# A change to a kernel

A Trainium2 kernel in raw Bass. Each change is traced through the code before it is run; then its result is given, and at the end why.

## The inputs

From the reference program:

~~~python
D_MODEL = 1024
BATCH = 1
SEQ = 256
DEPTH = 1
N_META = 16
EPS = 1e-6
MLA_HEADS = 8
Q_LORA = 384
KV_LORA = 256
QK_NOPE = 64
QK_ROPE = 32
V_DIM = 64
ROPE_BASE = 10000.0
Q_BLOCK = 128
LRU_WIDTH = D_MODEL
LRU_BLOCKS = 8
LRU_BW = LRU_WIDTH // LRU_BLOCKS
CONV_WIDTH = 4
LRU_C = 8.0
N_EXPERTS = 32
TOP_K = 4
D_FF = D_MODEL
SWIGLU_ALPHA = 1.702
SWIGLU_LIMIT = 7.0
EXPERT_BLOCK = 128
OFF_CQ = 0
OFF_CKV = OFF_CQ + Q_LORA
OFF_KR = OFF_CKV + KV_LORA
OFF_RX = OFF_KR + QK_ROPE
OFF_RG = OFF_RX + LRU_WIDTH
OFF_GATE = OFF_RG + LRU_WIDTH
D_IN = OFF_GATE + 2 * D_MODEL
kernel_name = 'hybrid_mla_rglru_moe_meta'
_drawn_inputs = setup_inputs
def setup_inputs(seed: int = 0) -> dict:
    key = jax.random.key(seed)
    ks = jax.random.split(key, 32)
    f32 = jnp.float32
    def nrm(k, shape, scale):
        return jax.random.normal(k, shape, f32) * scale
    def gain(k, shape):
        return 1.0 + 0.01 * jax.random.normal(k, shape, f32)
    L = DEPTH
    a0 = jax.random.uniform(ks[13], (L, LRU_WIDTH), f32, 0.9, 0.999)
    return {
        'x': nrm(ks[0], (BATCH, SEQ, D_MODEL), 1.0),
        'meta_tokens': nrm(ks[1], (N_META, D_MODEL), 1.0),
        'norm_mix_g': gain(ks[2], (L, D_MODEL)),
        'w_in': nrm(ks[3], (L, D_MODEL, D_IN), D_MODEL ** -0.5),
        'b_gate': nrm(ks[4], (L, 2 * D_MODEL), 0.02),
        'q_norm_g': gain(ks[5], (L, Q_LORA)),
        'w_uq': nrm(ks[6], (L, Q_LORA, MLA_HEADS * (QK_NOPE + QK_ROPE)), Q_LORA ** -0.5),
        'kv_norm_g': gain(ks[7], (L, KV_LORA)),
        'w_ukv': nrm(ks[8], (L, KV_LORA, MLA_HEADS * (QK_NOPE + V_DIM)), KV_LORA ** -0.5),
        'w_ao': nrm(ks[9], (L, MLA_HEADS * V_DIM, D_MODEL), (MLA_HEADS * V_DIM) ** -0.5),
        'conv_w': nrm(ks[10], (L, CONV_WIDTH, LRU_WIDTH), CONV_WIDTH ** -0.5),
        'conv_b': nrm(ks[11], (L, LRU_WIDTH), 0.02),
        'w_rg_a': nrm(ks[12], (L, LRU_BLOCKS, LRU_BW, LRU_BW), LRU_BW ** -0.5),
        'b_rg_a': nrm(ks[14], (L, LRU_WIDTH), 0.02),
        'w_rg_x': nrm(ks[15], (L, LRU_BLOCKS, LRU_BW, LRU_BW), LRU_BW ** -0.5),
        'b_rg_x': nrm(ks[16], (L, LRU_WIDTH), 0.02),
        'rg_lambda': jnp.log(a0) - jnp.log1p(-a0),
        'w_ro': nrm(ks[17], (L, LRU_WIDTH, D_MODEL), LRU_WIDTH ** -0.5),
        'w_out': nrm(ks[18], (L, D_MODEL, D_MODEL), D_MODEL ** -0.5),
        'norm_ffn_g': gain(ks[19], (L, D_MODEL)),
        'w_router': nrm(ks[20], (L, D_MODEL, N_EXPERTS), D_MODEL ** -0.5),
        'b_router': nrm(ks[21], (L, N_EXPERTS), 0.01),
        'w_up': nrm(ks[22], (L, N_EXPERTS, D_MODEL, 2 * D_FF), D_MODEL ** -0.5),
        'b_up': nrm(ks[23], (L, N_EXPERTS, 2 * D_FF), 0.02),
        'w_down': nrm(ks[24], (L, N_EXPERTS, D_FF, D_MODEL), D_FF ** -0.5),
        'b_down': nrm(ks[25], (L, N_EXPERTS, D_MODEL), 0.02),
        'norm_final_g': gain(ks[26], (D_MODEL,)),
    }
def setup_inputs(seed=0):
    import zlib
    import numpy as np
    out = dict(_drawn_inputs(seed))
    spreads = {}
    factors = {'b_gate': 3.245,
     'q_norm_g': 4.503,
     'kv_norm_g': 3.686,
     'b_rg_a': 33.802,
     'b_rg_x': 13.977,
     'b_up': 5.218,
     'b_down': 20.99,
     'norm_final_g': 176.431,
     'conv_b': 3.084,
     'norm_ffn_g': 3.097,
     'b_router': 4.33}
    for name, (base, spread) in spreads.items():
        noise = np.random.default_rng([zlib.crc32(name.encode()), seed]).standard_normal(out[name].shape)
        drawn = base * np.exp(spread * noise) if base else spread * noise
        out[name] = __import__('jax').numpy.asarray(drawn.astype(out[name].dtype))
    for name, factor in factors.items():
        out[name] = (out[name] * factor).astype(out[name].dtype)
    return out
~~~

## The kernel

This version passes the check below. Parts that the changes do not touch are left out, as marked.

~~~python
import math
from contextlib import ExitStack
import numpy as np
import concourse.bass as bass
from concourse import mybir
F32 = mybir.dt.float32
I32 = mybir.dt.int32
ALU = mybir.AluOpType
ACT = mybir.ActivationFunctionType
AX_X = mybir.AxisListType.X
P = 128
D = 1024
N_META = 16
SEQ = 256
T = SEQ + N_META
EPS = 1e-6
HEADS = 8
Q_LORA, KV_LORA = 384, 256
NOPE, ROPE, VD = 64, 32, 64
QD = NOPE + ROPE
# ... lines 21 to 23 left out
E = 32
TOP_K = 4
# ... lines 26 to 33 left out
KT = D // P
QT = Q_LORA // P
KVT = KV_LORA // P
TT = SEQ // P
SCALE = (NOPE + ROPE) ** -0.5
GELU_C = math.sqrt(2.0 / math.pi)
MASKED = -3.0e38
SLOTS = 16
SLOT = 2048
CAP = 64
BLOCKS = SEQ // CAP
UNROLL = 4
GROUPS = E // UNROLL
PER_EXPERT = 12
SPAN = 2
UNITS_E = PER_EXPERT // SPAN
NCOL = E * BLOCKS + UNROLL
# ... lines 51 to 58 left out
CA = {}
# ... lines 60 to 64 left out
CB = {}
_n = 0
for _name, _w in (("upper", 128), ("slot_id", 128), ("pick", NCOL), ("block_base", NCOL)):
    CB[_name] = (_n, _n + _w)
    _n += _w
NCB = _n
def constants():
    a = np.zeros((P, NCA), np.float32)
    a[:, slice(*CA["ident"])] = np.eye(P, dtype=np.float32)
    q, k = np.arange(P)[:, None], np.arange(P)[None, :]
    a[:, CA["mask"][0] + 144:CA["mask"][1]] = np.where(k <= q, 0.0, MASKED)
# ... lines 76 to 78 left out
    rot = np.zeros((ROPE, ROPE), np.float32)
    for r in range(half):
        rot[r + half, r] = -1.0
        rot[r, r + half] = 1.0
    a[NOPE:QD, slice(*CA["rot"])] = rot
    inv = (np.float32(ROPE_BASE) ** (-np.arange(0, ROPE, 2, dtype=np.float32) / np.float32(ROPE))).astype(np.float32)
    ang = np.arange(T, dtype=np.float32)[:, None] * inv[None, :]
    a[NOPE:QD, slice(*CA["cos"])] = np.tile(np.cos(ang).astype(np.float32).T, (2, 1))
# ... lines 87 to 93 stand in the diff
    return a, b
def mixer_loads():
    loads = [("in", 0, 256), ("in", 256, 256), ("in", 512, 160), ("in", OFF_RX, 256), ("in", OFF_RG, 256),
             ("uq", 0, 384), ("uq", 384, 384), ("ukv", 0, 1024), ("gates", 0, 2)]
    for p in range(1, 4):
        loads += [("in", OFF_RX + 256 * p, 256), ("in", OFF_RG + 256 * p, 256), ("gates", 2 * p, 2)]
    loads += [("in", OFF_GATE + D + 256 * p, 256) for p in range(4)]
# ... lines 101 to 108 left out
def load_width(kind, w):
    return {"in": KT * w, "ro": KT * w, "uq": QT * w, "ukv": KVT * w, "ao": 4 * w, "out": 2 * D, "gates": 4 * P}[kind]
def pack_mixer(g):
    packed = np.zeros((M0, P, SLOT), np.float32)
    for n, (kind, a, w) in enumerate(LOADS):
        if kind == "gates":
            both = np.stack([g["w_rg_a"][0, a:a + w], g["w_rg_x"][0, a:a + w]], axis=0)
# ... lines 116 to 122 left out
def layer(nc, x_in, xT_in, vec_in, ca_in, cb_in, w_mix,
          norm_ffn_g, w_router, b_router, w_exp, b_up, b_down, norm_final_g, out):
    with ExitStack() as ctx:
        def sb(name, shape, dt=F32):
            return ctx.enter_context(nc.sbuf_tensor(name, shape, dt))
        def sem(name):
            return ctx.enter_context(nc.semaphore(name))
# ... lines 130 to 134 left out
        SPARE = 32
        work = sb("work", [P, WORK])
        ps = ctx.enter_context(nc.psum_tensor("ps", [P, 8, 512], F32))
        at = [0]
        def view(n, start=None):
            a = at[0] if start is None else start
            if start is None:
                at[0] += n
            assert a + n <= WORK, (a, n)
            return work[:, a:a + n]
# ... lines 145 to 167 left out
        S = view(2 * 2 * T, gel_at + KT * SEQ + 256).rearrange("p (b h t) -> p b h t", b=2, h=2)
# ... lines 169 to 171 left out
        sqq = view(QT * SEQ, rg_at + 4 * D - 768).rearrange("p (k t) -> p k t", k=QT)
# ... lines 173 to 182 left out
        UNIT = SPAN * SLOT
        LATE = SPARE + 4 * UNIT
        xn2 = view(TT * D, LATE).rearrange("p (i d) -> p i d", i=TT)
        sqx = xn2
        gfin = xn2[:, 0, :]
        X = view(TT * D, LATE + 2048).rearrange("p (i d) -> p i d", i=TT)
        hg = view(512, LATE + 2048)
        hl = view(512, LATE + 2560)
        sg = view(512, LATE + 3072)
        actT = view(512, LATE + 3584).rearrange("p (j t) -> p j t", j=4)
# ... lines 193 to 216 stand in the diff
        slot_id = ca[:, late_ca + 528:late_ca + 656]
        pick_e = ca[:, late_ca + 656:late_ca + 656 + NCOL]
        flag_i = sb("flag_i", [1, 1], I32)
        def ring_unit(j):
            s = (M0 + SPAN * j) % SLOTS
            return ring[:, s:s + SPAN, :].rearrange("p s n -> p (s n)")
        def spare_unit(j):
            return view(UNIT, SPARE + UNIT * j)
# ... lines 225 to 229 left out
        PAIR += [view(2 * UNIT, SPARE), ring[:, (M0 + 12) % SLOTS:(M0 + 12) % SLOTS + 4, :].rearrange("p s n -> p (s n)"),
                 view(2 * UNIT, SPARE + 2 * UNIT)]
        junk = RING[1][:, 0:D]
        fin = RING[0][:, 0:TT * D].rearrange("p (i d) -> p i d", i=TT)
        ident = ca[:, slice(*CA["ident"])]
        ones = ca[:, slice(*CA["ones"])]
        maskc = ca[:, slice(*CA["mask"])]
        head = ca[:, slice(*CA["head"])]
        rotm = ca[NOPE:QD, slice(*CA["rot"])]
        cosT = ca[NOPE:QD, slice(*CA["cos"])]
        sinT = ca[NOPE:QD, slice(*CA["sin"])]
# ... lines 241 to 244 left out
        def col(n):
            a = sm_n[0]
            sm_n[0] += n
            assert sm_n[0] <= 160
            return small[:, a:a + n]
        hc2 = col(8)
        hc = col(8)
        nhc = col(8)
        hba = col(8)
        hbx = col(8)
        hbg = col(16)
        sp = col(32)
        dummy = col(1)
        epsc = col(1)
        mx = col(4)
        nmx = col(4)
# ... lines 261 to 270 stand in the diff
        ssh = col(4)
        rsf = col(2)
        slot_loaded = [sem(f"slot_loaded{s}") for s in range(SLOTS)]
        unit_loaded = [sem(f"unit{r}_loaded") for r in range(2 * UNITS_E)]
        pair_loaded = [sem(f"pair{q}_loaded") for q in range(UNITS_E)]
        weights_used = sem("weights_used")
        const_in, vec_in_s, x_in_s = (
            sem(n) for n in ("const_in", "vec_in_s", "x_in_s"))
        xT_in_s = [sem(f"xT_in{c}") for c in range(4)]
        moe_in, bdn_in, gfin_in = (
            sem(n) for n in ("moe_in", "bdn_in", "gfin_in"))
        dve_chain = sem("dve_chain")
        softplus_in, sp_exp, hc_ready, consts_set = (
            sem(n) for n in ("softplus_in", "sp_exp", "hc_ready", "consts_set"))
        xsq_act, xsq_dve, xsum_done, xstd_done, xn_ready = (
            sem(n) for n in ("xsq_act", "xsq_dve", "xsum_done", "xstd_done", "xn_ready"))
        rstd_ready, rstd_done, sel0_ready, logits_read = (
            sem(n) for n in ("rstd_ready", "rstd_done", "sel0_ready", "logits_read"))
        xs_read = sem("xs_read")
        proj_done, proj_read, lora_sq, lora_sum, lora_var = (
            sem(n) for n in ("proj_done", "proj_read", "lora_sq", "lora_sum", "lora_var"))
        lora_std, lora_ready, krot_done, qrot_done, rope_ready = (
            sem(n) for n in ("lora_std", "lora_ready", "krot_done", "qrot_done", "rope_ready"))
        scores_done, scores_read, rowmax_ready, exp_done, probs_ready = (
            sem(n) for n in ("scores_done", "scores_read", "rowmax_ready", "exp_done", "probs_ready"))
        probsT_done, probsT_ready, attn_done, attn_ready = (
            sem(n) for n in ("probsT_done", "probsT_ready", "attn_done", "attn_ready"))
        conv_ready, gelu_arg, gelu_tanh, gelu_free, lru_tanh = (
            sem(n) for n in ("conv_ready", "gelu_arg", "gelu_tanh", "gelu_free", "lru_tanh"))
        lru_arg, lru_sqrt, recurrence_done = (
            sem(n) for n in ("lru_arg", "lru_sqrt", "recurrence_done"))
        branch_done, branch_read, out_done, h_half, h_sumsq = (
            sem(n) for n in ("branch_done", "branch_read", "out_done", "h_half", "h_sumsq"))
        h_var, h_std, xn2_ready = (
# ... lines 305 to 312 stand in the diff
            sem(n) for n in ("gather_done", "xeT_ready", "seeded", "counts_read"))
        gpickT_done, gpickT_ready, hidden_read, glu_ready, sig_done = (
            sem(n) for n in ("gpickT_done", "gpickT_ready", "hidden_read", "glu_ready", "sig_done"))
        lin_ready, act_ready, actT_done, actT_ready, y_ready = (
            sem(n) for n in ("lin_ready", "act_ready", "actT_done", "actT_ready", "y_ready"))
        turn2_done, turn2_ready, y2_ready, last_scat = (
            sem(n) for n in ("turn2_done", "turn2_ready", "y2_ready", "last_scat"))
        f_sumsq, f_std, f_rs, gained, fin_dve, fin_act, out_stored = (
            sem(n) for n in ("f_sumsq", "f_std", "f_rs", "gained", "fin_dve", "fin_act", "out_stored"))
        more_done = sem("more_done")
# ... lines 323 to 342 left out
        def _(spe):
            for c in (0, 2):
                spe.dma_start(xT[:, 2 * c:2 * c + 2, :], xT_in[:, 2 * c:2 * c + 2, :]).then_inc(xT_in_s[c], 16)
            spe.dma_start(vec[:, :], vec_in[:, :]).then_inc(vec_in_s, 16)
            for n, (kind, a, w) in enumerate(LOADS):
                s = n % SLOTS
                if n >= SLOTS:
                    spe.wait_ge(weights_used, n - SLOTS + 1)
                used = load_width(kind, w)
                spe.dma_start(ring[:, s, 0:used], w_mix[n, :, 0:used]).then_inc(slot_loaded[s], 16)
                if n == 5:
                    for k in range(TT):
                        spe.dma_start(X[:, k, :], x_in[0, P * k:P * k + P, :]).then_inc(x_in_s, 16)
            def fetch(n, c):
                r = UNITS_E * (n % 2) + c
                spe.dma_start(RING[r], w_exp[n, c // 2, :, UNIT * (c % 2):UNIT * (c % 2) + UNIT]).then_inc(unit_loaded[r], 16)
            for c in range(6):
                spe.wait_ge(weights_used, M0 - SLOTS + SPAN * (c + 1))
                fetch(0, c)
            spe.wait_ge(proj_done, len(jobs))
            spe.wait_ge(attn_ready, NU)
            fetch(1, 0)
            fetch(1, 1)
            spe.wait_ge(branch_read, 16)
            fetch(1, 5)
# ... lines 368 to 374 stand in the diff
                spe.dma_start(RING[0][:, SLOT * h:SLOT * h + SLOT], w_exp[2, 0, :, SLOT * h:SLOT * h + SLOT])\
                   .then_inc(unit_loaded[0], 16)
            for n, c in [(2, c) for c in range(1, UNITS_E)] + [(3, c) for c in range(UNITS_E)]:
                spe.wait_ge(weights_used, M0 + PER_EXPERT * (n - 2) + SPAN * (c + 1))
                fetch(n, c)
            def fetch_pair(it, u, p):
                spe.dma_start(PAIR[3 * (u % 2) + p], w_exp[it * UNROLL + (u + 4), p, :, :])\
                   .then_inc(pair_loaded[3 * (u % 2) + p], 16)
            with spe.Fori(0, (E - 8) // UNROLL) as it:
                for u in range(UNROLL):
                    for p in range(3):
                        spe.wait_ge(weights_used, it * (UNROLL * PER_EXPERT) + (M0 + PER_EXPERT * (u + 2) + 4 * (p + 1)))
                        fetch_pair(it, u, p)
            for u in range(2):
                for p in range(3):
                    spe.wait_ge(weights_used, M0 + PER_EXPERT * (E - 6 + u) + 4 * (p + 1))
                    fetch_pair((E - 8) // UNROLL, u, p)
            for n, c in [(E - 2, c) for c in range(4)] + [(E - 1, c) for c in range(4)] + [(E - 2, 4), (E - 2, 5)]:
                spe.wait_ge(weights_used, M0 + PER_EXPERT * (n - 2) + SPAN * (c + 1))
                fetch(n, c)
            for t in range(4):
                spe.wait_ge(weights_used, M0 + PER_EXPERT * (E - 3) + KT + SPAN * (t // 2 + 1))
                spe.dma_start(RING[10 + t // 2][:, SLOT * (t % 2):SLOT * (t % 2) + SLOT],
                              w_exp[E - 1, 2, :, SLOT * t:SLOT * t + SLOT]).then_inc(slot_loaded[8 + t], 16)
            spe.wait_ge(flag_ready, 1)
            over = spe.value_load(flag_i[0:1, 0:1], min_val=0, max_val=1)
            with spe.If(over > 0):
                with spe.Fori(0, BLOCKS - 1) as j:
                    with spe.Fori(0, E) as e:
                        spe.wait_ge(weights_used, j * (E * PER_EXPERT) + e * PER_EXPERT + (M0 + E * PER_EXPERT))
# ... lines 405 to 407 left out
                spe.wait_ge(more_done, (BLOCKS - 1) * E + 1)
            spe.wait_ge(gather_done, E)
            spe.dma_start(gfin, norm_final_g.rearrange("(a d) -> a d", a=1).broadcast_to([P, D])).then_inc(gfin_in, 16)
            for i in range(TT):
                for c, ready in ((0, fin_dve), (1, fin_act)):
                    spe.wait_ge(ready, i + 1)
                    spe.dma_start(out[0, P * i:P * i + P, 512 * c:512 * c + 512], fin[:, i, 512 * c:512 * c + 512])\
                       .then_inc(out_stored, 16)
            spe.wait_ge(out_stored, 16 * 2 * TT)
        @block.tensor
        def _(pe):
# ... lines 419 to 644 left out
            for p in range(4):
                for i in (2 * p, 2 * p + 1):
                    project(("gr", i), OFF_GATE + D + P * i, P, N_META, T, last=(i % 2 == 1))
# ... lines 648 to 651 left out
            for g in range(2):
# ... lines 653 to 658 left out
                for i in range(4):
                    b = branch_begin()
                    for k in range(4):
                        ins = nc.tensor.matmul(ps[:, b, 0:SEQ], wv[:, k, P * i:P * i + P], oT[:, k, :],
                                               start=(k == 0), stop=(k == 3))
                        if k == 0:
# ... lines 665 to 685 stand in the diff
                for r in range(4):
                    n = load_at[("out", 2 * r)]
                    if i == 0:
                        wait_load(n)
                        if r == 3:
# ... lines 691 to 694 left out
                            ins = nc.tensor.matmul(ps[:, 2 * i + c, :], mT[:, 2 * r + k, P * i:P * i + P],
                                                   wv[:, k, 512 * c:512 * c + 512],
                                                   start=(r == 0 and k == 0), stop=(r == 3 and k == 1))
                            if i == 0 and k == 0 and c == 0:
                                settle(ins)
# ... lines 700 to 712 stand in the diff
                    nc.tensor.matmul(ps[CAP * c:CAP * c + CAP, b, :], sel[E * q:E * q + E, par, :],
                                     bup[E * q:E * q + E, :], start=True, stop=False)
# ... lines 715 to 727 stand in the diff
            nc.tensor.matmul(ps[:, 3, 0:E], ones, selm[:, 1, :], start=False, stop=True).then_inc(pos_done, 1)
            def gather(h):
                for j in range(4):
                    for i in range(TT):
                        ins = nc.tensor.matmul(ps[:, 3 - h, P * j:P * j + P], xn2[:, i, P * (4 * h + j):P * (4 * h + j) + P],
                                               pick[:, i, :, :], start=(i == 0), stop=(i == TT - 1))
                return ins
# ... lines 735 to 738 left out
            def scatter(i, rows, turned):
                for c in range(2):
                    ins = nc.tensor.matmul(ps[:, 4 + 2 * i + c, :], turned[CAP * c:CAP * c + CAP, i, :],
                                           rows[CAP * c:CAP * c + CAP, :], start=False, stop=True,
# ... lines 743 to 807 left out
            def odd(n, unit_of):
# ... lines 809 to 819 left out
                pe.wait_ge(pick_ready, n + 3)
                gather(0).then_inc(gather_done, 1)
                pe.wait_ge(gpickT_ready, n + 1)
                gather(1).then_inc(gather_done, 1)
                pe.wait_ge(hidden_read, n + 1)
                up_bias(0)
                pe.wait_ge(xeT_ready, n + 3)
# ... lines 827 to 843 stand in the diff
                        ins = nc.tensor.transpose(ps[:, 2, P * i:P * i + P], gate[:, i, 0:P], ident)
                    ins.then_inc(gateT_done, 1)
                if k == 6:
                    pe.wait_ge(y_ready, 1)
                    pe.wait_ge(bdn_in, 32)
                    for i in range(TT):
                        for c in range(2):
                            nc.tensor.matmul(ps[:, 4 + 2 * i + c, :], gpickT[CAP * c:CAP * c + E, i, :], y[CAP * c:CAP * c + E, :],
# ... lines 852 to 923 left out
            with pe.If(over > 0):
                with pe.Fori(0, BLOCKS - 1) as j:
                    with pe.Fori(0, E) as e:
# ... lines 927 to 930 left out
                        gather(1).then_inc(gather_done, 1)
# ... lines 932 to 945 left out
        def _(act):
# ... lines 947 to 951 left out
            for c in (0, 2):
                act.wait_ge(xT_in_s[c], 16)
                nc.scalar.activation(xsq[:, 2 * c:2 * c + 2, :], xT[:, 2 * c:2 * c + 2, :], ACT.Square).then_inc(xsq_act, 1)
            act.wait_ge(xsum_done, 1)
            nc.scalar.activation(rx_std, ps[:, 7, 0:T // 4], ACT.Sqrt, bias=epsc, scale=1.0 / D).then_inc(xstd_done, 1)
            act.wait_ge(softplus_in, 1)
            nc.scalar.activation(sp[:, 0:8], sp[:, 0:8], ACT.Exp, scale=-1.0).then_inc(sp_exp, 1)
# ... lines 959 to 1015 left out
            def attention_read(s):
                if s >= 2:
# ... lines 1018 to 1020 left out
                    nc.scalar.activation(oT[:, g, P * b:P * b + P], ps[:, 3, 0:P], ACT.Copy).then_inc(attn_ready, 1)
# ... lines 1022 to 1029 left out
            def attention_exp(s):
# ... lines 1031 to 1034 left out
                for c in range(2):
                    j = 2 * (s % 2) + c
                    ins = nc.scalar.activation(S[:, s % 2, c, 0:nk(b)], S[:, s % 2, c, 0:nk(b)], ACT.Exp, bias=nmx[:, j:j + 1],
                                               accum_out=sm[:, j:j + 1])
                ins.then_inc(exp_done, 1)
            def moe_loads(job):
# ... lines 1041 to 1044 left out
                if job == ("gr", 4):
                    act.dma_start(wr, w_router[0].rearrange("(k p) e -> p k e", p=P)).then_inc(moe_in, 16)
                if job == ("gr", 5):
                    act.dma_start(brt, b_router[0:1, :].broadcast_to([P, E])).then_inc(moe_in, 16)
                if job == ("gr", 6):
                    act.dma_start(upper, cb_in[:, slice(*CB["upper"])]).then_inc(moe_in, 16)
                if job == ("gr", 7):
                    act.dma_start(block_base, cb_in[:, slice(*CB["block_base"])]).then_inc(moe_in, 16)
                if job == ("ga", 0):
                    act.wait_ge(attn_ready, NU)
                    act.dma_start(gffn, norm_ffn_g[0:1, :].broadcast_to([P, D])).then_inc(moe_in, 16)
                if job == ("ga", 1):
                    act.dma_start(slot_id, cb_in[:, slice(*CB["slot_id"])]).then_inc(moe_in, 16)
                if job == ("ga", 2):
                    act.dma_start(pick_e, cb_in[:, slice(*CB["pick"])]).then_inc(moe_in, 16)
            def gelu(p):
                act.wait_ge(gelu_arg, p + 1)
                nc.scalar.activation(ug, ug, ACT.Tanh, scale=GELU_C).then_inc(gelu_tanh, 1)
            def decay(p):
# ... lines 1064 to 1066 left out
                for k in range(2):
                    i = 2 * p + k
                    nc.scalar.activation(av[:, k, :], tr[:, k, :], ACT.Exp, bias=hc[:, i:i + 1], scale=hc[:, i:i + 1])
                    nc.scalar.activation(th[:, k, :], tr[:, k, :], ACT.Tanh, bias=nhc[:, i:i + 1],
                                         scale=nhc[:, i:i + 1])
                    ins = nc.scalar.activation(tr[:, k, :], tr[:, k, :], ACT.Exp, bias=hc2[:, i:i + 1],
                                               scale=hc2[:, i:i + 1])
                ins.then_inc(lru_tanh, 1)
            def input_scale(p):
                act.wait_ge(lru_arg, p + 1)
                nc.scalar.activation(th, th, ACT.Sqrt, scale=0.25).then_inc(lru_sqrt, 1)
            for job in jobs:
                read(job)
                moe_loads(job)
                if job == ("rx", 1):
                    act.wait_ge(lora_var, 2)
                    nc.scalar.activation(rq, rq, ACT.Sqrt).then_inc(lora_std, 1)
                    nc.scalar.activation(rk, rk, ACT.Sqrt).then_inc(lora_std, 1)
# ... lines 1085 to 1087 left out
                    decay(job[1] // 2)
                    if job[1] > 1:
                        gelu(job[1] // 2)
                if job in step_after:
                    attention_read(step_after[job])
# ... lines 1093 to 1112 stand in the diff
                nc.scalar.activation(xeT[:, 4 * h:4 * h + 4, :], ps[:, 3 - h, :].rearrange("p (j t) -> p j t", j=4),
                                     ACT.Copy).then_inc(xeT_ready, 1)
            def read_route(turned, bank):
                return nc.scalar.activation(turned, ps[:, bank, 0:SEQ].rearrange("p (i t) -> p i t", i=TT), ACT.Copy)
            def read_act(n, turned, banks, o):
                for h in range(2):
                    act.wait_ge(actT_done, n * 2 + (h + 1))
                    nc.scalar.activation(turned[:, 2 * h:2 * h + 2, :],
# ... lines 1121 to 1134 stand in the diff
                act.wait_ge(glu_ready, n + 1)
                nc.scalar.activation(sg, hg, ACT.Sigmoid, scale=ALPHA).then_inc(sig_done, 1)
                act.wait_ge(gpickT_done, n + 1)
                read_route(gpickT, 2).then_inc(gpickT_ready, 1)
                read_act(n, actT, (3, 2), (0, 0))
                act.wait_ge(weights_used, n * PER_EXPERT + (M0 + PER_EXPERT))
                nc.scalar.activation(y, ps[:, 3, :], ACT.Copy).then_inc(y_ready, 1)
            def odd(n):
# ... lines 1143 to 1145 left out
                nc.scalar.activation(sg, hg, ACT.Sigmoid, scale=ALPHA).then_inc(sig_done, 1)
                for h in range(2):
                    act.wait_ge(gather_done, n + (h + 2))
                    read_gather(h)
                read_act(n, actT, (3, 2), (0, 0))
                act.wait_ge(weights_used, n * PER_EXPERT + (M0 + PER_EXPERT))
                nc.scalar.activation(y, ps[:, 3, :], ACT.Copy).then_inc(y_ready, 1)
# ... lines 1153 to 1162 left out
            nc.scalar.activation(sg, hg, ACT.Sigmoid, scale=ALPHA).then_inc(sig_done, 1)
# ... lines 1164 to 1167 left out
            nc.scalar.activation(sg, hg, ACT.Sigmoid, scale=ALPHA).then_inc(sig_done, 1)
# ... lines 1169 to 1172 left out
            nc.scalar.activation(y, ps[:, 3, :], ACT.Copy).then_inc(y_ready, 1)
            act.wait_ge(weights_used, M0 + E * PER_EXPERT)
            nc.scalar.activation(y2, ps[:, 1, :], ACT.Copy).then_inc(y2_ready, 1)
            with act.If(over > 0):
                with act.Fori(0, BLOCKS - 1) as j:
                    with act.Fori(0, E) as e:
                        n = j * E + e + E
                        act.wait_ge(gather_done, n + 1)
# ... lines 1181 to 1187 left out
                        nc.scalar.activation(sg, hg, ACT.Sigmoid, scale=ALPHA).then_inc(sig_done, 1)
                        read_act(n, actT, (3, 2), (0, 0))
                        act.wait_ge(weights_used, n * PER_EXPERT + (M0 + PER_EXPERT))
                        nc.scalar.activation(y, ps[:, 3, :], ACT.Copy).then_inc(y_ready, 1)
                act.wait_ge(more_done, (BLOCKS - 1) * E + 1)
            nc.scalar.activation(rs2[:, 0:1], rs2[:, 0:1], ACT.Sqrt)
            for i in range(TT):
# ... lines 1195 to 1197 left out
                nc.scalar.activation(junk.rearrange("p (c n) -> p c n", c=2), ps[:, 4 + 2 * i:6 + 2 * i, :], ACT.Square,
                                     accum_out=ssf[:, i:i + 1]).then_inc(f_sumsq, 1)
                act.wait_ge(f_sumsq, i + 1)
                nc.scalar.activation(rsf[:, i:i + 1], ssf[:, i:i + 1], ACT.Sqrt, bias=epsc, scale=1.0 / D).then_inc(f_std, 1)
# ... lines 1202 to 1207 left out
        def _(dve):
            chain = [0]
            def link(ins):
                chain[0] += 1
                ins.then_inc(dve_chain, 1)
                dve.wait_ge(dve_chain, chain[0])
# ... lines 1214 to 1216 left out
            V.memset(ones, 1.0).then_inc(consts_set, 1)
# ... lines 1218 to 1279 left out
            V.tensor_scalar(rq, ps[:, 4, 0:SEQ], 1.0 / Q_LORA, EPS, ALU.mult, ALU.add).then_inc(lora_var, 1)
            V.tensor_scalar(rk, ps[:, 5, 0:T], 1.0 / KV_LORA, EPS, ALU.mult, ALU.add).then_inc(lora_var, 1)
# ... lines 1282 to 1322 left out
            def gelu_end(p):
                dve.wait_ge(gelu_tanh, p + 1)
                V.scalar_tensor_tensor(out=gel[:, 2 * p:2 * p + 2, :], in0=ug, scalar=1.0, in1=xg,
                                       op0=ALU.add, op1=ALU.mult).then_inc(gelu_free, 1)
            def recur_arg(p):
# ... lines 1328 to 1330 left out
                V.scalar_tensor_tensor(out=th, in0=tr, scalar=1.0, in1=th, op0=ALU.add, op1=ALU.mult).then_inc(lru_arg, 1)
# ... lines 1332 to 1340 left out
            def softmax_in(s):
# ... lines 1342 to 1347 left out
                V.scalar_tensor_tensor(out=S[:, k, :, 0:w], in0=ps[:, 4:6, 0:w], scalar=SCALE,
                                       in1=maskc[:, T - w:T].rearrange("p (a t) -> p a t", a=1).broadcast_to([P, 2, w]),
                                       op0=ALU.mult, op1=ALU.add).then_inc(scores_read, 1)
# ... lines 1351 to 1369 left out
            def merge_rec(i):
                dve.wait_ge(proj_read, JOB[("gr", i)] + 1)
                dve.wait_ge(branch_done, i + 1)
                V.scalar_tensor_tensor(out=mT[:, i, :], in0=mT[:, i, :], scalar=1.0, in1=ps[:, (7, 3)[i % 2], 0:SEQ],
                                       op0=ALU.add, op1=ALU.mult).then_inc(branch_read, 1)
            def merge_attn(i):
# ... lines 1376 to 1379 left out
                V.tensor_tensor(mT[:, i, :], mT[:, i, :], ta[:, i % 4, :], ALU.add).then_inc(branch_read, 1)
# ... lines 1381 to 1403 left out
            def pick_tokens(n):
                at_slot = slot_id.rearrange("p (i u t) -> p i u t", i=1, u=2).broadcast_to([P, TT, 2, CAP])
                wanted = posm[:, :, bass.ds(n, 2)].rearrange("p i (u t) -> p i u t", t=1).broadcast_to([P, TT, 2, CAP])
                return V.tensor_tensor(pick, at_slot, wanted, ALU.is_equal)
            def route(n):
                for i in range(TT):
                    ins = V.tensor_scalar(gpick[:, i, :], slot_id, posm[:, i, bass.ds(n, 1)], gate[:, i, bass.ds(n, 1)],
                                          ALU.is_equal, ALU.mult)
                return ins
            def select(n, par):
                return V.tensor_scalar(sel[:, par, :], ones[:, 0:CAP], pick_e[:, bass.ds(n, 1)], None, ALU.mult)
# ... lines 1415 to 1427 stand in the diff
                if i == 0:
                    dve.wait_ge(out_done, 1)
                else:
                    dve.wait_ge(weights_used, M0)
                for c in range(2):
                    xi = X[:, i, 512 * c:512 * c + 512]
                    ins = V.scalar_tensor_tensor(out=xi, in0=ps[:, 2 * i + c, :], scalar=0.5, in1=xi,
                                                 op0=ALU.mult, op1=ALU.add)
                    ins.then_inc(h_half, 1)
                if i == 0:
                    dve.wait_ge(moe_in, 16 * 11)
                    g8 = vec[:, VEC_AT["norm_ffn_g"]:VEC_AT["norm_ffn_g"] + KT].rearrange("p (k a) -> p k a", a=1)
# ... lines 1440 to 1485 stand in the diff
            link(V.reciprocal(esum, esum))
            for i in range(TT):
                for j in range(BLOCKS + 1):
                    w = min(E, NCOL - E * j)
                    ins = V.tensor_scalar(gate[:, i, E * j:E * j + w], lg[:, i, 0:w], esum[:, i:i + 1], None, ALU.mult)
# ... lines 1491 to 1496 stand in the diff
            link(V.tensor_scalar(cmax[:, 1:2], cmax[:, 0:1], CAP + 0.5, None, ALU.is_gt))
            V.tensor_copy(flag_i[0:1, 0:1], cmax[0:1, 1:2]).then_inc(flag_ready, 1)
            def activation(n, used):
                dve.wait_ge(weights_used, used)
                V.tensor_scalar(hg, ps[:, 0, :], LIMIT, None, ALU.min).then_inc(glu_ready, 1)
                V.tensor_scalar(hl, ps[:, 1, :], LIMIT, -LIMIT, ALU.min, ALU.max).then_inc(hidden_read, 1)
                dve.wait_ge(hidden_read, n + 1)
                V.scalar_tensor_tensor(out=hl, in0=hl, scalar=1.0, in1=hg, op0=ALU.add, op1=ALU.mult)\
                 .then_inc(lin_ready, 1)
                dve.wait_ge(lin_ready, n + 1)
                dve.wait_ge(sig_done, n + 1)
                V.tensor_tensor(hl, hl, sg, ALU.mult).then_inc(act_ready, 1)
            def even(n):
                dve.wait_ge(gather_done, n + 2)
                pick_tokens(n + 2).then_inc(pick_ready, 2)
# ... lines 1512 to 1520 left out
            dve.wait_ge(gather_done, 2)
            pick_tokens(2).then_inc(pick_ready, 2)
# ... lines 1523 to 1591 left out
~~~

## The check

Each version is built for the chip and then run in the instruction-level simulator with its race detector on. The run must end, and the outputs must be finite and agree with the reference within bounds. A version can fail by a data race, a semaphore race, a deadlock, NaN or inf, wrong values, a read of memory that it has not written, or a refusal by the build. The simulator fills memory that was never written with NaN and refuses most reads of bytes that still belong to an earlier tile. The race detector takes semaphore waits and drains, with what follows from them, as order. Queue order serves between TensorE's matmuls and transposes, except in the row-tile case below; on another engine it does not order a compute instruction's write after an earlier compute instruction's read, whatever the distance. It also counts as data races, when nothing orders them, two engines on one PSUM bank and 32-partition quadrant, reads included; two matmuls from different row tiles of one tiling mode into one bank and quadrant; and two Pool instructions in which different Q7 cores both read or both write the same 16 partitions, the cores being counted from each operand's start partition. A wait on an engine's compute instruction covers its earlier compute instructions. Most reads of SBUF or PSUM bytes last written under another tensor's name are refused, padding included.

## Change 1, to the kernel above

~~~diff
--- before.py
+++ after.py
@@ -87,7 +87,7 @@
     a[NOPE:QD, slice(*CA["sin"])] = np.tile(np.sin(ang).astype(np.float32).T, (2, 1))
     b = np.zeros((P, NCB), np.float32)
     b[:, slice(*CB["upper"])] = np.triu(np.ones((P, P), np.float32), 1)
-    b[:, slice(*CB["slot_id"])] = np.arange(P) % CAP
+    b[:, slice(*CB["slot_id"])] = np.arange(P) % CAP + 1
     n = np.arange(NCOL)
     b[:, slice(*CB["pick"])] = (n[None, :] % E == np.arange(P)[:, None] % E)
     b[:, slice(*CB["block_base"])] = CAP * (n // E)
@@ -193,24 +193,27 @@
         y = view(512, LATE + 3584)
         bup = view(512, LATE + 4096)
         sel = view(2 * CAP, LATE + 4608).rearrange("p (b t) -> p b t", b=2)
+        selm = view(TT * E, LATE + 4608 + CAP).rearrange("p (i e) -> p i e", i=TT)
         xeT = view(KT * P, LATE + 4736).rearrange("p (k t) -> p k t", k=KT)
         hT = view(KT * P, LATE + 4736).rearrange("p (k t) -> p k t", k=KT)
         actT2 = view(512, LATE + 4736).rearrange("p (j t) -> p j t", j=4)
         gpickT = view(TT * P, LATE + 5760).rearrange("p (i t) -> p i t", i=TT)
         wr = view(KT * E, LATE + 5760).rearrange("p (k e) -> p k e", k=KT)
-        tmp = view(6 * E, LATE + 5760).rearrange("p (k e) -> p k e", k=6)
-        selm = view(TT * E, LATE + 5952).rearrange("p (i e) -> p i e", i=TT)
+        rank = view(TT * E, LATE + 5760).rearrange("p (i e) -> p i e", i=TT)
         pick = view(TT * P, LATE + 6016).rearrange("p (i u t) -> p i u t", i=TT, u=2)
         upper = view(P, LATE + 6016)
+        logT = view(P, LATE + 6144)
         gpick = view(TT * P, LATE + 6272).rearrange("p (i t) -> p i t", i=TT)
-        lg = view(TT * E, LATE + 6272).rearrange("p (i e) -> p i e", i=TT)
-        brt = view(E, LATE + 6336)
-        block_base = view(NCOL, LATE + 6368)
+        lgs = view(TT * (TOP_K + E), LATE + 6272).rearrange("p (i e) -> p i e", i=TT)
+        lg = lgs[:, :, TOP_K:]
+        brt = view(E, LATE + 6344)
+        block_base = view(NCOL, LATE + 6376)
         assert LATE + 6528 <= WORK
         counts = view(E, 0)
         y2 = hg
         gpickT2 = view(TT * P, LATE + 3072).rearrange("p (i t) -> p i t", i=TT)
         gffn = view(D, SPARE + 2 * UNIT)
+        topless = view(TT * (TOP_K + E), SPARE + 2 * UNIT + D).rearrange("p (i e) -> p i e", i=TT)
         late_ca = CA["mask"][0]
         posm = ca[:, late_ca:late_ca + TT * NCOL].rearrange("p (i n) -> p i n", i=TT)
         gate = ca[:, late_ca + 264:late_ca + 264 + TT * NCOL].rearrange("p (i n) -> p i n", i=TT)
@@ -261,10 +264,11 @@
         sm = col(4)
         rsm = col(4)
         ss2 = col(2)
+        ss2h = col(1)
+        ssb = col(1)
         rs2 = col(2)
         top8 = col(16)
         nm1 = col(2)
-        ngt = col(2)
         esum = col(2)
         cmax = col(2)
         ssf = col(2)
@@ -305,8 +309,8 @@
             sem(n) for n in ("h_var", "h_std", "xn2_ready"))
         wr_ready, hT_done, hT_ready, hT_ready2, logits_done = (
             sem(n) for n in ("wr_ready", "hT_done", "hT_ready", "hT_ready2", "logits_done"))
-        mask_ready, gexp_done, pos_done, pos_done_read, gate_ready = (
-            sem(n) for n in ("mask_ready", "gexp_done", "pos_done", "pos_done_read", "gate_ready"))
+        mask_ready, gexp_done, pos_done, logT_done, logT_ready, gate_ready = (
+            sem(n) for n in ("mask_ready", "gexp_done", "pos_done", "logT_done", "logT_ready", "gate_ready"))
         gateT_done, flag_ready, pick_ready, route_ready = (
             sem(n) for n in ("gateT_done", "flag_ready", "pick_ready", "route_ready"))
         gather_done, xeT_ready, seeded, counts_read = (
@@ -368,7 +372,7 @@
             for c in (2, 3):
                 spe.wait_ge(weights_used, M0 - SLOTS + SPAN * (c + 5))
                 fetch(1, c)
-            spe.wait_ge(xn2_ready, TT)
+            spe.wait_ge(xn2_ready, TT + 1)
             fetch(1, 4)
             for h in range(SPAN):
                 spe.wait_ge(weights_used, M0 + h + 1)
@@ -665,21 +669,23 @@
                             settle(ins)
                     ins.then_inc(branch_done, 1)
                 owed[0] += 1
-            def turn_h(i):
-                for k in range(KT):
-                    if k % 4 == 0:
-                        pe.wait_ge(h_half, 2 * i + k // 4 + 1)
-                    ins = nc.tensor.transpose(ps[:, 4 + 2 * i + k // 4, P * (k % 4):P * (k % 4) + P],
+            def turn_h(i, c):
+                pe.wait_ge(h_half, 2 * i + c + 1)
+                for k in range(4 * c, 4 * c + 4):
+                    ins = nc.tensor.transpose(ps[:, 4 + 2 * i + c, P * (k % 4):P * (k % 4) + P],
                                               X[:, i, P * k:P * k + P], ident)
-                    if k % 4 == 3:
-                        ins.then_inc(hT_done, 1)
+                ins.then_inc(hT_done, 1)
             def router(i):
                 pe.wait_ge(hT_ready, i + 1)
                 for k in range(KT):
                     if k == 4:
                         pe.wait_ge(hT_ready2, i + 1)
-                    ins = nc.tensor.matmul(ps[:, i, 0:E], hT[:, k, :], wr[:, k, :], start=(k == 0), stop=(k == KT - 1))
-                ins.then_inc(logits_done, 1)
+                    q = E * (k % 4)
+                    ins = nc.tensor.matmul(ps[q:q + E, 0, 0:P], wr[:, k, :], hT[:, k, :], start=(k < 4), stop=(k >= 4))
+                ins.then_inc(logT_done, 1)
+            def fold(i):
+                pe.wait_ge(logT_ready, i + 1)
+                nc.tensor.matmul(ps[:, 1, E * i:E * i + E], logT, pick_e[:, 0:E], start=True, stop=True).then_inc(logits_done, 1)
             pe.wait_ge(proj_read, len(jobs))
             pe.wait_ge(branch_read, 15)
             for i in range(TT):
@@ -700,13 +706,15 @@
                     if i == 1:
                         ins.then_inc(weights_used, 1)
                         if r == 2:
-                            turn_h(0)
+                            turn_h(0, 0)
+                            turn_h(0, 1)
                 if i == 0:
                     ins.then_inc(out_done, 1)
             pe.wait_ge(wr_ready, 1)
             router(0)
-            turn_h(1)
-            router(1)
+            turn_h(1, 0)
+            fold(0)
+            turn_h(1, 1)
             def up_bias(par):
                 for q in range(4):
                     c, b = q % 2, q // 2
@@ -715,13 +723,15 @@
             def seed(i, c):
                 return nc.tensor.matmul(ps[:, 4 + 2 * i + c, :], ident, X[:, i, 512 * c:512 * c + 512], start=True, stop=True)
             seed(0, 0)
+            router(1)
+            fold(1)
             pe.wait_ge(sel0_ready, 1)
             pe.wait_ge(logits_read, 1)
             up_bias(0)
-            seed(0, 1)
             pe.wait_ge(mask_ready, 1)
             nc.tensor.matmul(ps[:, 2, 0:E], upper, selm[:, 0, :], start=True, stop=True)
             nc.tensor.matmul(ps[:, 2, E:2 * E], ones, selm[:, 0, :], start=True, stop=False, skip_group_check=True)
+            pe.wait_ge(mask_ready, 2)
             nc.tensor.matmul(ps[:, 2, E:2 * E], upper, selm[:, 1, :], start=False, stop=True, skip_group_check=True)\
               .then_inc(pos_done, 1)
             nc.tensor.matmul(ps[:, 3, 0:E], ones, selm[:, 0, :], start=True, stop=False)
@@ -827,17 +837,22 @@
                 pe.wait_ge(act_ready, n + 1)
                 turn_act()
                 down(n, unit_of)
-            seed(1, 0)
             pe.wait_ge(xn2_ready, TT)
             pe.wait_ge(pick_ready, 2)
             pe.wait_ge(counts_read, 1)
             gather(0).then_inc(gather_done, 1)
-            gather(1).then_inc(gather_done, 1)
             seed(1, 1).then_inc(seeded, 1)
             def first_start(k):
                 if k % 4 == 0:
                     pe.wait_ge(xeT_ready, k // 4 + 1)
             def first_between(k):
+                if k == 1:
+                    pe.wait_ge(xn2_ready, TT + 1)
+                    gather(1).then_inc(gather_done, 1)
+                if k == 2:
+                    seed(0, 1)
+                if k == 3:
+                    seed(1, 0)
                 if k == 4:
                     pe.wait_ge(gate_ready, 1)
                     for i in range(TT):
@@ -1093,20 +1108,29 @@
                     attention_exp(step_after[job])
                 if (job[0] == "rx" and job[1] % 2 == 0 and job[1] > 1) or job == ("gr", 0):
                     input_scale(3 if job[0] == "gr" else job[1] // 2 - 1)
-            for i in range(TT):
-                act.wait_ge(h_half, 2 * i + 2)
-                if i == 0:
-                    nc.scalar.activation(sqx[:, i, :], X[:, i, :], ACT.Square, accum_out=ss2[:, i:i + 1])\
-                      .then_inc(h_sumsq, 1)
+            def read_hT(i):
                 act.wait_ge(hT_done, 2 * i + 1)
                 nc.scalar.activation(hT[:, 0:4, :], ps[:, 4 + 2 * i, :].rearrange("p (k t) -> p k t", k=4),
                                      ACT.Copy).then_inc(hT_ready, 1)
-                if i == 1:
-                    nc.scalar.activation(sqx[:, i, :], X[:, i, :], ACT.Square, accum_out=ss2[:, i:i + 1])\
-                      .then_inc(h_sumsq, 1)
-                act.wait_ge(h_var, i + 1)
-                nc.scalar.activation(rs2[:, i:i + 1], ss2[:, i:i + 1], ACT.Sqrt).then_inc(h_std, 1)
-            act.wait_ge(mask_ready, 1)
+            def read_logT(i):
+                act.wait_ge(logT_done, i + 1)
+                nc.scalar.activation(logT, ps[:, 0, 0:P], ACT.Copy).then_inc(logT_ready, 1)
+            act.wait_ge(h_half, 2)
+            nc.scalar.activation(sqx[:, 0, :], X[:, 0, :], ACT.Square, accum_out=ss2[:, 0:1]).then_inc(h_sumsq, 1)
+            read_hT(0)
+            act.wait_ge(h_var, 1)
+            nc.scalar.activation(rs2[:, 0:1], ss2[:, 0:1], ACT.Sqrt).then_inc(h_std, 1)
+            read_logT(0)
+            act.wait_ge(h_half, 3)
+            nc.scalar.activation(sqx[:, 1, 0:512], X[:, 1, 0:512], ACT.Square, accum_out=ss2[:, 1:2]).then_inc(h_sumsq, 1)
+            read_hT(1)
+            act.wait_ge(h_half, 4)
+            nc.scalar.activation(sqx[:, 1, 512:1024], X[:, 1, 512:1024], ACT.Square, accum_out=ss2h).then_inc(h_sumsq, 1)
+            act.wait_ge(h_sumsq, 3)
+            act.wait_ge(h_var, 2)
+            nc.scalar.activation(rs2[:, 1:2], ss2h, ACT.Sqrt, bias=ssb, scale=1.0 / D).then_inc(h_std, 1)
+            read_logT(1)
+            act.wait_ge(mask_ready, TT)
             for i in range(TT):
                 nc.scalar.activation(lg[:, i, :], lg[:, i, :], ACT.Exp, bias=nm1[:, i:i + 1]).then_inc(gexp_done, 1)
             def read_gather(h):
@@ -1121,14 +1145,15 @@
                                          ps[:, banks[h], o[h]:o[h] + 256].rearrange("p (j t) -> p j t", j=2), ACT.Copy)                      .then_inc(actT_ready, 1)
             act.wait_ge(pos_done, 2)
             nc.scalar.activation(counts, ps[:, 3, 0:E], ACT.Copy).then_inc(counts_read, 1)
-            for h in range(2):
-                act.wait_ge(gather_done, h + 1)
-                read_gather(h)
+            act.wait_ge(gather_done, 1)
+            read_gather(0)
             act.wait_ge(seeded, 1)
-            act.wait_ge(xn2_ready, TT)
+            act.wait_ge(xn2_ready, TT + 1)
             act.wait_ge(hT_done, 2 * TT)
             for c in range(2):
                 act.dma_start(y[CAP * c:CAP * c + E, :], b_down[0, :, 512 * c:512 * c + 512]).then_inc(bdn_in, 16)
+            act.wait_ge(gather_done, 2)
+            read_gather(1)
             act.wait_ge(gateT_done, 1)
             read_route(gpickT, 2).then_inc(y_ready, 1)
             def even(n):
@@ -1415,13 +1440,16 @@
             t8 = top8.rearrange("p (i k) -> p i k", i=TT)
             def logits(i):
                 dve.wait_ge(logits_done, i + 1)
-                link(V.scalar_tensor_tensor(out=lg[:, i, :], in0=ps[:, i, 0:E], scalar=rs2[:, i:i + 1], in1=brt,
+                link(V.scalar_tensor_tensor(out=lg[:, i, :], in0=ps[:, 1, E * i:E * i + E], scalar=rs2[:, i:i + 1], in1=brt,
                                             op0=ALU.mult, op1=ALU.add))
                 if i == 1:
                     dve.sem_inc(logits_read, 1)
-                return V.max(t8[:, i, :], lg[:, i, :])
-            def normed(i):
-                V.scalar_tensor_tensor(out=xn2[:, i, :], in0=X[:, i, :], scalar=rs2[:, i:i + 1], in1=gffn,
+                link(V.max(t8[:, i, :], lgs[:, i, :]))
+            def choose(i):
+                link(V.match_replace(topless[:, i, :], t8[:, i, :], lgs[:, i, :], MASKED))
+                V.tensor_tensor(selm[:, i, :], topless[:, i, TOP_K:], lg[:, i, :], ALU.not_equal).then_inc(mask_ready, 1)
+            def normed(i, lo, hi):
+                V.scalar_tensor_tensor(out=xn2[:, i, lo:hi], in0=X[:, i, lo:hi], scalar=rs2[:, i:i + 1], in1=gffn[:, lo:hi],
                                        op0=ALU.mult, op1=ALU.mult).then_inc(xn2_ready, 1)
             dve.wait_ge(x_in_s, 16 * TT)
             for i in range(TT):
@@ -1440,46 +1468,38 @@
                     V.tensor_tensor(wr, wr, g8.broadcast_to([P, KT, E]), ALU.mult).then_inc(wr_ready, 1)
                     V.tensor_scalar(sel[:, 0, :], ones[:, 0:CAP], pick_e[:, 0:1], None, ALU.mult)\
                      .then_inc(sel0_ready, 1)
-                if i == 0:
-                    dve.wait_ge(h_sumsq, i + 1)
-                    V.tensor_scalar(ss2[:, i:i + 1], ss2[:, i:i + 1], 1.0 / D, EPS, ALU.mult, ALU.add).then_inc(h_var, 1)
+                    V.memset(lgs[:, :, 0:TOP_K], -MASKED)
+                    dve.wait_ge(h_sumsq, 1)
+                    V.tensor_scalar(ss2[:, 0:1], ss2[:, 0:1], 1.0 / D, EPS, ALU.mult, ALU.add).then_inc(h_var, 1)
+                else:
+                    dve.wait_ge(h_sumsq, 2)
+                    V.tensor_scalar(ssb, ss2[:, 1:2], 1.0 / D, EPS, ALU.mult, ALU.add).then_inc(h_var, 1)
+                    logits(0)
                 dve.wait_ge(hT_done, 2 * i + 2)
                 V.tensor_copy(hT[:, 4:8, :], ps[:, 5 + 2 * i, :].rearrange("p (k t) -> p k t", k=4))\
                  .then_inc(hT_ready2, 1)
                 if i == 1:
-                    logits(0)
-                    dve.wait_ge(h_sumsq, i + 1)
-                    V.tensor_scalar(ss2[:, i:i + 1], ss2[:, i:i + 1], 1.0 / D, EPS, ALU.mult, ALU.add).then_inc(h_var, 1)
+                    choose(0)
                 dve.wait_ge(h_std, i + 1)
                 link(V.reciprocal(rs2[:, i:i + 1], rs2[:, i:i + 1]))
-                if i == 0:
-                    normed(0)
-            ins = logits(1)
-            link(ins)
-            V.tensor_scalar(nm1.rearrange("p (i k) -> p i k", k=1), t8[:, :, 0:1], -1.0, None, ALU.mult)
-            k4 = t8[:, :, TOP_K - 1:TOP_K].broadcast_to([P, TT, E])
-            gt, eq, rank = (tmp[:, 2 * q:2 * q + 2, :] for q in range(3))
-            V.tensor_tensor(eq, lg, k4, ALU.is_equal)
-            link(V.tensor_tensor(gt, lg, k4, ALU.is_gt))
-            link(V.tensor_reduce(ngt, gt, AX_X, ALU.add))
-            for i in range(TT):
-                ins = V.tensor_tensor_scan(rank[:, i, :], ones[:, 0:E], eq[:, i, :], ngt[:, i:i + 1], ALU.mult, ALU.add)
-            link(ins)
-            link(V.scalar_tensor_tensor(out=eq, in0=rank, scalar=TOP_K + 0.5, in1=eq, op0=ALU.is_lt, op1=ALU.mult))
-            V.tensor_tensor(selm, gt, eq, ALU.add).then_inc(mask_ready, 1)
-            normed(1)
-            dve.wait_ge(mask_ready, 1)
+                normed(i, 0, D if i == 0 else 512)
+            logits(1)
+            V.tensor_scalar(nm1.rearrange("p (i k) -> p i k", k=1), t8[:, :, TOP_K:TOP_K + 1], -1.0, None, ALU.mult)
+            choose(1)
+            normed(1, 512, D)
+            dve.wait_ge(mask_ready, TT)
             dve.wait_ge(pos_done, 1)
             link(V.scalar_tensor_tensor(out=rank, in0=ps[:, 2, 0:TT * E].rearrange("p (i e) -> p i e", i=TT), scalar=1.0,
                                         in1=selm, op0=ALU.add, op1=ALU.mult))
+            V.tensor_tensor(pick, slot_id.rearrange("p (i u t) -> p i u t", i=1, u=2).broadcast_to([P, TT, 2, CAP]),
+                            rank[:, :, 0:2].rearrange("p i (u t) -> p i u t", t=1).broadcast_to([P, TT, 2, CAP]),
+                            ALU.is_equal).then_inc(pick_ready, 2)
             for j in range(BLOCKS + 1):
                 w = min(E, NCOL - E * j)
                 bb = block_base[:, E * j:E * j + w].rearrange("p (a n) -> p a n", a=1).broadcast_to([P, TT, w])
-                ins = V.scalar_tensor_tensor(out=posm[:, :, E * j:E * j + w], in0=rank[:, :, 0:w], scalar=-1.0,
-                                             in1=bb, op0=ALU.add, op1=ALU.subtract)
-                if j == 0:
-                    link(ins)
-                    pick_tokens(0).then_inc(pick_ready, 2)
+                ins = V.scalar_tensor_tensor(out=posm[:, :, E * j:E * j + w], in0=rank[:, :, 0:w], scalar=1.0,
+                                             in1=bb, op0=ALU.mult, op1=ALU.subtract)
+            link(ins)
             dve.wait_ge(gexp_done, TT)
             link(V.tensor_tensor(lg, lg, selm, ALU.mult))
             link(V.tensor_reduce(esum, lg, AX_X, ALU.add))
@@ -1491,6 +1511,7 @@
             ins.then_inc(gate_ready, 1)
             dve.wait_ge(gate_ready, 1)
             route(0)
+            dve.wait_ge(pos_done, 2)
             select(1, 1).then_inc(route_ready, 1)
             dve.wait_ge(counts_read, 1)
             link(V.tensor_reduce(cmax[:, 0:1], counts, AX_X, ALU.max))
~~~

### Trace

1. Hunks in order.
- Constants: `slot_id` becomes 1..64.
- Views: `selm` moves to LATE+4672..4736. `tmp` goes. `rank` takes LATE+5760..5824, `logT` LATE+6144..6272, `lgs` LATE+6272..6344, `brt` 6344..6376, `block_base` 6376..6508. `topless` sits behind `gffn` in spare unit 2.
- Columns: `ss2h` and `ssb` replace `ngt`. Semaphores: `logT_done` and `logT_ready` replace `pos_done_read`.
- SP: fetch(1, 4) waits `xn2_ready` 3.
- PE: `turn_h` is split, the router is transposed into bank 0, `fold` writes bank 1, `mask_ready` counts two, and gather(1) and two seeds move into `first_between`.
- ACT: the second square is halved, `read_logT` is added, read_gather(1) comes later.
- DVE: top-k by max and `match_replace`; `normed` by columns; earlier `pick`; a `pos_done` 2 wait.

2. Router arithmetic. For k=0..3, `ps[q:q + E, 0, 0:P]` with q=0,32,64,96 starts four groups, and k=4..7 adds to them. Does one start clear another's bits? The Trainium skill's PSUM page makes the cleared region bank × written quadrant, so four 32-row outputs are independent. `wr[:, k, :]` is [128,32] and `hT[:, k, :]` is [128,128], giving [32,128]. `fold` multiplies `logT` by `pick_e[:, 0:E]`, which is 1 where e equals p % 32. It therefore sums the four partial rows into [tokens, 32]. All contraction uses 128 rows, so no row tiles differ. fold(1) clears bits in bank 1 but not fold(0)'s data.

3. Bank 0. Can router(1) overwrite it under ACT's read_logT(0)? fold(0) waits `logT_ready` 1 and precedes router(1) on PE. up_bias(0) follows fold(1), which waits `logT_ready` 2. Router(0) needs hT_ready 1, behind ACT's `h_half` 2, so DVE has left banks 0 and 1.

4. Bank 1. Can fold(1) collide with DVE logits(0)? DVE runs logits(0), linked, before the i=1 `tensor_copy` that raises `hT_ready2` to 2. router(1) waits `hT_ready2` 2 before k=4, and fold(1) comes behind it. up_bias(0) waits `logits_read`, raised after the linked read of logits(1). Both conflicts are closed.

5. hT and logT reuse. read_hT(1) waits `hT_done` 3 from turn_h(1, 0), issued after router(0). The DVE half waits `hT_done` 4. read_logT(1) waits `logT_done` 2, which covers fold(0)'s read.

6. Progress. PE turn_h(0,0) and (0,1) give hT_done 2. ACT squares, reads hT, waits h_var 1, then logT_done 1. DVE raises h_var 1 and hT_ready2 1 without needing logT. For i=1, ACT squares the first half at `h_half` 3 giving h_sumsq 2; DVE computes `ssb`, h_var 2, then logits(0) from fold(0). PE does turn_h(1, 1), so DVE gets hT_done 4. ACT reaches h_half 4, h_sumsq 3, then the root, then logT_done 2. No step needs a later one.

7. Variance. `ssb` = first/D + EPS, and Sqrt(ss2h/D + ssb) is the correct root. ACT waits on `h_sumsq` 3 for its own accumulator. Two columns go and two arrive, so the 160 limit is unmoved.

8. Top-k. Is the `lgs` prefix written before `max`? `V.memset(lgs[:, :, 0:TOP_K], -MASKED)` precedes link(reciprocal) of i=0, whose wait covers it. Max over 36 values gives four 3e38 then the top four logits, so t8[4] is the maximum and `nm1` uses that column. `match_replace` removes eight occurrences, four of them in the prefix; `not_equal` leaves ones on four logits. Value 3e38 is finite in fp32. Both stages are linked, and operands are all SBUF fp32. For the treatment of repeated values the Trainium skill does not say more; one replacement per listed value is the plain reading, and it also handles tied logits.

9. selm on sel's second half. up_bias(0) uses par 0. select(1, 1) overwrites selm after `pos_done` 2, the last PE read of it; DVE's own reads in `rank` and `lg*selm` were linked. The first PE read waits mask_ready 1; the selm[1] read waits 2.

10. topless is in the same unit as gffn. PAIR[5] is the view at SPARE+2*UNIT, so unit 10, fetch(1, 4), covers it. SP waits `xn2_ready` 3, from normed(1, 512, D), behind choose(1). Mixer data there is dead, since DVE has waited weights_used M0.

11. Other aliases. `pick` covers `upper` and `logT`: it is written after pos_done 1, behind both `upper` matmuls and fold(1). `rank` covers `wr`, read last by router(1). `gpick` covers lgs and block_base: posm is linked and gate_ready waited. gpickT covers rank only after gateT_done, itself behind gate_ready. block_base now reaches LATE+6508, eight columns beyond before, while loaded at ("gr", 7); the mixer views that could lie there are left out.

12. Values. rank = (before + 1)*selm is 1..n or 0. slot_id is 1..64, so `rank[:, :, 0:2]` gives experts 0 and 1. posm = rank - 64*block; unselected tokens are at most 0 and match nothing. Widths are 32,32,32,32,4, totalling 132.

13. ACT exp waits mask_ready 2, covering nm1 and both choose reads of lg. DVE then waits gexp_done 2.

14. Gathers. gather(0) reads columns 0..511 of both token tiles: xn2_ready 2 is normed(0) plus normed(1, 0, 512). Bank 3 is free by counts_read, bank 2 by pick_ready, behind linked rank. gather(1) reads columns 512..1023 after xn2_ready 3. At k=4 the loop also needs xeT_ready 2; ACT reaches read_gather(1) after seeded, xn2_ready 3 and the DMA issue, none behind k=4. pick_tokens(2) waits gather_done 2.

15. Seeds. Could X be overwritten before seed(0, 1) at k=2 or seed(1, 0) at k=3? hl and sg alias those halves, but `activation` waits on weights_used for the up projection, and sg follows glu_ready. `y` aliases X[:, 1, 512:], read by seed(1, 1) before `seeded`; the DMA also waits xn2_ready 3 and hT_done 4, and ACT's square is covered by h_sumsq 3. Banks 4..7 were drained before router(1) finished. The b_down products enter at k=6, after every seed.

16. Weighing. No fault follows from the printed lines. The riskiest new access is fold(1) writing bank 1, which DVE reads in logits(0); router(1)'s `pe.wait_ge(hT_ready2, i + 1)` closes it. Remaining doubt lies in block_base's eight columns and in match_replace. The forecast is a pass.

Verdict before the run: it passes the check (chance of passing: 83 in 100).

### Result

The version passed the check. It also gave the right result on a Trainium2 chip.

## Why change 1 passed

A near version failed with a data race:

~~~text
RaceCondition: Single-core race (core 0)
WRITE(work) without proper synchronization with prior op READ(work) which is PE instruction #676, but this WRITE is only synchronized with PE instructions through #675.
Prior Instruction I-1314 :  PE Matmult out=[dt.float32@ps_set+1536:[[4096, 128], [1, 32]]] in=[dt.float32@work_set+21088:[[22944, 128], [1, 32]], dt.float32@ca_set:[[1106, 128], [1, 128]]] start_tensor_calc=True stop_tensor_calc=False tile_size=(128, 128) tile_position=(0, 0) 
[cut]
~~~

From that version to this one:

~~~diff
--- before.py
+++ after.py
@@ -1512,4 +1512,5 @@
             dve.wait_ge(gate_ready, 1)
             route(0)
+            dve.wait_ge(pos_done, 2)
             select(1, 1).then_inc(route_ready, 1)
             dve.wait_ge(counts_read, 1)
~~~

The tightest place is the new home of `selm`. `sel` starts at `LATE + 4608` with `2 * CAP` columns, and `selm` at `LATE + 4608 + CAP` fills the same 64 columns as `sel[:, 1, :]`. `select(1, 1)` on DVE therefore writes over the mask that PE still multiplies for the counts.

LATE is 32 + 4 × 4096 = 16416, so `selm` starts at 21088. The near version's message names a PE Matmult reading `work_set+21088` into `ps_set+1536`, which is bank 3 (3 × 512), with start and no stop. That is `nc.tensor.matmul(ps[:, 3, 0:E], ones, selm[:, 0, :], start=True, stop=False)`. DVE had waited only `pos_done` 1, on the matmul just before it, which fits "only synchronized with PE instructions through #675". `dve.wait_ge(counts_read, 1)` comes after `select` and cannot help.

Here `dve.wait_ge(pos_done, 2)` stands before `select(1, 1)`. The second increment is on the last matmul reading `selm`, and a wait on an engine's compute instruction covers its earlier compute instructions. The rule comes from the check and the message. The message does not name the writer; `select(1, 1)` is the likely one, since the added line guards it.

The trace in hindsight. The forecast was right. Step 9 decided it: `selm` under `sel`'s second half, closed by `pos_done` 2 as the last PE read, which is the fault the near version shows. Step 16 ranks fold(1) on bank 1 as riskiest instead; its closing line holds. The sums recount: `lgs` 72 columns, `block_base` ending at LATE+6508, eight past the former 6500, NCOL 132. Step 10's "so unit 10, fetch(1, 4), covers it" and its dead mixer data rest on left-out views. Step 8's one replacement per listed value was a plain reading. The pass and the right result on the chip settle, for this run, the doubts about `match_replace` and `block_base`; tied logits were not shown to be run.

To carry over. When a buffer is moved under another name's second half, find the last read on every engine of the old contents and check that the first overwrite is ordered after that read, as by a wait on it or on a later compute instruction of its engine, since a wait on the preceding matmul leaves the next ones open.
